# A change to a kernel

A Trainium2 kernel in Tile. Each change is traced through the code before it is run; then its result is given, and at the end why.

## The inputs

From the reference program:

~~~python
D_MODEL = 1024
BATCH = 1
SEQ = 512
DEPTH = 1
CHUNK = 64
N_META = 16
Q_BLOCK = 128
D_MIX = D_MODEL
FOX_HEADS = 8
FOX_HEAD_DIM = 64
FOX_WIDTH = FOX_HEADS * FOX_HEAD_DIM
HG_HEADS = 4
HG_EXPAND = 128
HG_HEAD_V = (D_MIX - FOX_WIDTH) // HG_HEADS
HG_K = HG_HEADS * HG_EXPAND
HG_V = HG_HEADS * HG_HEAD_V
D_FF = -(-8 * D_MODEL // (3 * 256)) * 256
EPS = 1e-6
MASK_VALUE = -1e30
LOG_F_MIN = -30.0
IN_SIZES = (FOX_WIDTH, FOX_WIDTH, FOX_WIDTH, FOX_HEADS, HG_K, HG_K, HG_V, HG_V)
IN_COLS = sum(IN_SIZES)
DEPTH_2 = 2
GRID_W = 64
CTX_LEN = 256
N_MIXERS = 2
HEAD_DIM = 64
DA_HEADS = D_MODEL // (2 * HEAD_DIM)
NA_HEADS = D_MODEL // HEAD_DIM
NA_WIN_ROWS = 8
NA_WIN_COLS = 16
D_FF_2 = ((8 * D_MODEL + 3 * 256 - 1) // (3 * 256)) * 256
ROPE_THETA = 10000.0
_drawn_inputs = setup_inputs
def setup_inputs(seed=0):
    out = dict(first_inputs(seed))
    for name, value in second_inputs(seed + 1).items():
        if name != "x":
            out[name + "_2"] = value
    return out
def setup_inputs(seed=0):
    import zlib
    import numpy as np
    out = dict(_drawn_inputs(seed))
    spreads = {}
    factors = {'norm_mix_w': 3.626,
     'hgrn_norm_w': 6.253,
     'norm_ffn_w': 4.3,
     'norm_final_w': 2.773,
     'norm_mix_2': 6.58,
     'norm_ffn_2': 3.185,
     'da_lambda_q1_2': 4.394,
     'da_lambda_k1_2': 8.0,
     'da_subln_2': 5.378,
     'na_rpb_2': 56.538,
     'norm_final_2': 8.144}
    for name, (base, spread) in spreads.items():
        noise = np.random.default_rng([zlib.crc32(name.encode()), seed]).standard_normal(out[name].shape)
        drawn = base * np.exp(spread * noise) if base else spread * noise
        out[name] = __import__('jax').numpy.asarray(drawn.astype(out[name].dtype))
    for name, factor in factors.items():
        out[name] = (out[name] * factor).astype(out[name].dtype)
    return out
~~~

## The kernel

This version passes the check below. Parts that the changes do not touch are left out, as marked.

~~~python
from contextlib import ExitStack
from itertools import chain
import numpy as np
import concourse.bass as bass
import concourse.tile as tile
from concourse import mybir
F32 = mybir.dt.float32
F32R = mybir.dt.float32r
BF16 = mybir.dt.bfloat16
U8 = mybir.dt.uint8
I32 = mybir.dt.int32
AF = mybir.ActivationFunctionType
ALU = mybir.AluOpType
AX = mybir.AxisListType
PSUM = bass.MemoryType.PSUM
DRAM = bass.MemoryType.DRAM
D = 1024
KT = D // 128
T = 512
NT = T // 128
CTX = 256
NM = 16
TM = NM + T
FF = 2816
FT = FF // 128
FH = FT // 2
EPS = 1e-6
FOX_H = 8
HG_H = 4
LEVELS = (64, 32, 16, 8, 4, 2)
FPARTS = (8, 7, 7)
LAM_INIT = 0.8 - 0.6 * float(np.exp(-0.3 * 0))
NAK = CTX + 5 * 128
AHEAD = 100
def f32(ap):
    return ap.bitcast(F32)
class Pool:
    def __init__(self, es, tc, name, bufs, space=None, side=None, **tags):
        kw = {"reuse_waits": "tile"} if space != DRAM else {}
        if space is not None:
            kw["space"] = space
        if side is not None:
            kw["side"] = side
        self.others = {}
        self.p, self.bufs, self.tags = es.enter_context(tc.tile_pool(name=name, bufs=bufs, **kw)), bufs, tags
    def tile(self, shape, dt, tag=None, name=None):
        tag = tag or name
        if tag in self.others:
            return self.others[tag].tile(shape, dt, tag, name)
        return self.p.tile(shape, dt, tag=tag, name=name, bufs=self.tags.get(tag, self.bufs))
class Kern:
    def __init__(self, ctx, tc, a, o):
        self.ctx, self.tc, self.nc, self.a, self.o = ctx, tc, tc.nc, a, o
        self.const = Pool(ctx, tc, "const", 1)
        self.dram = Pool(ctx, tc, "dram", 1, DRAM)
        self.xnp = Pool(ctx, tc, "xn", 16)
        self.wp = Pool(ctx, tc, "w", 2, wraw=3)
        self.ps = Pool(ctx, tc, "ps", 1, PSUM, acc=2)
        self.last = {}
        self.pss, self.wx, self.wturn, self.due, self.rest = None, None, 0, [], []
        ctx.callback(lambda: self.pss.close())
        self.tmp = Pool(ctx, tc, "tmp", 4)
        self.small = Pool(ctx, tc, "small", 4)
    def scores_psum(self, **tags):
        if self.pss is not None:
            self.pss.close()
        self.pss = ExitStack()
        p = Pool(self.pss, self.tc, "pss", 1, PSUM, **tags)
        self.ps.others = {t: p for t in tags}
    def load(self, pool, name, ap, dt=F32, shape=None, **kw):
        t = pool.tile(list(shape or ap.shape), dt, name=name, **kw)
        self.nc.sync.dma_start(t, ap)
        return t
    def mm(self, out, lhsT, rhs, start, stop):
        self.last["pe"] = self.nc.tensor.matmul(out, lhsT, rhs, start=start, stop=stop)
    def split_w(self, src, kt, cols, view=None, pool=None):
        nc = self.nc
        raw = self.wp.tile([128, kt, cols], F32, tag="wraw", name="wraw")
        nc.sync.dma_start(raw if view is None else view(raw), src)
        pool = pool or self.wp
        if self.wx is not None:
            self.wturn ^= 1
            pool = self.wx if self.wturn else self.wp
        hi = pool.tile([128, kt, cols], F32R, tag="whi", name="whi")
        lo = pool.tile([128, kt, cols], F32R, tag="wlo", name="wlo")
        with self.tc.high_priority(offset=AHEAD):
            nc.scalar.copy(hi, raw)
            nc.vector.tensor_tensor(out=lo, in0=raw, in1=f32(hi), op=ALU.subtract)
        return [hi[:, k] for k in range(kt)], [lo[:, k] for k in range(kt)]
    def mm3(self, out, wh, wl, xh, xl, first=True, last=True):
        n = len(wh)
        for k in range(n):
            self.mm(out, wh[k], xh[k], first and k == 0, False)
            self.mm(out, wh[k], xl[k], False, False)
            self.mm(out, wl[k], xh[k], False, last and k == n - 1)
    def mm3s(self, outs, xh, xl, together):
        n = len(xh)
        cuts = [slice(k, k + 1) for k in range(n)] if together else [slice(0, n)]
        for c in cuts:
            for out, wh, wl in outs:
                self.mm3(out, wh[c], wl[c], xh[c], xl[c], c.start == 0, c.stop == n)
    def split(self, hi, lo, src, scale=None):
        self.nc.scalar.copy(hi, src)
        return self.nc.vector.tensor_tensor(out=lo, in0=src, in1=f32(hi), op=ALU.subtract)
    def rsqrt(self, y, x):
        nc = self.nc
        u, p = (self.small.tile(list(x.shape), F32, tag=t, name=t) for t in ("rsq", "rsp"))
# ... lines 108 to 117 left out
    def mm_sum(self, out, tiles):
        for i, t in enumerate(tiles):
            self.mm(out, t, self.ones[:, 0:1], i == 0, i == len(tiles) - 1)
    def rstd_rows(self, psp, sq, n, count):
        nt = n // 128
        w = 128
        ps = psp.tile([128, 512], F32, tag="o", name="ps_ss")
        for i in range(nt):
            self.mm_sum(ps[:w, i:i + 1], [t[:, w * i:w * i + w] for t in sq])
        return self.rstd_bc(psp, ps[:w, :nt], w, nt, count)
    def rstd_bc(self, psp, ss, w, nt, count):
        nc, n = self.nc, w * nt
        ms = self.small.tile([w, nt], F32, tag="ms", name="ms")
        r = self.small.tile([w, nt], F32, tag="rstd", name="rstd")
        nc.vector.tensor_scalar(out=ms, in0=ss, scalar1=1.0 / count, scalar2=EPS, op0=ALU.mult, op1=ALU.add)
        self.rsqrt(r, ms)
        pb = psp.tile([128, 512], F32, tag="t", name="ps_rb")
        for i in range(nt):
            self.mm(pb[:, w * i:w * i + w], r[:, i:i + 1].broadcast_to([w, 128]), self.ident[:w, :w], True, True)
        return pb[:, :n]
    def add_sq(self, s, n, c0, c1):
        nc = self.nc
        for q, w in enumerate(s["sq"]):
            if n == 0 and c0 == 0:
                s["acc", q] = self.gp.tile([128, s["n"]], F32, tag=f"acc{q}{s['n']}", name="acc")
            if n >= KT - 2:
                t = s["sq", n, q, c0] = self.gp.tile([128, c1 - c0], F32, tag=f"sq{n}{q}{c1 - c0}", name="sq")
            else:
                t = s["acc", q][:, c0:c1] if n == 0 else self.gp.tile([128, c1 - c0], F32, tag="sq", name="sq")
            nc.scalar.activation(out=t, in_=s["h"][n][:, c0:c1], func=AF.Square, scale=D ** -0.5 if w is None else w[:, n:n + 1])
            if 0 < n < KT - 2:
                acc = s["acc", q][:, c0:c1]
                s["add"] = self.last["pool"] = nc.gpsimd.tensor_tensor(out=acc, in0=acc, in1=t, op=ALU.add)
    def seg_sq(self, seg, q=0):
        s, c0, c1 = seg
        return [s["acc", q][:, c0:c1]] + [s["sq", n, q, c0] for n in (KT - 2, KT - 1)]
    def norm_apply(self, hi, lo, h, rb, w, shift=None):
        nc = self.nc
        n = h.shape[-1]
        t = self.tmp.tile([128, n], F32, tag="t", name="nt")
        nc.vector.tensor_tensor(out=t, in0=h, in1=rb, op=ALU.mult)
        if shift is None:
            nc.scalar.activation(out=hi, in_=t, func=AF.Copy, scale=w)
            nc.vector.scalar_tensor_tensor(out=lo, in0=t, scalar=w, in1=f32(hi), op0=ALU.mult, op1=ALU.subtract)
        else:
            nc.scalar.activation(out=hi, in_=t, func=AF.Identity, scale=w, bias=shift)
            nc.vector.tensor_scalar(out=t, in0=t, scalar1=w, scalar2=shift, op0=ALU.mult, op1=ALU.add)
            nc.vector.tensor_tensor(out=lo, in0=t, in1=f32(hi), op=ALU.subtract)
    def setup(self):
# ... lines 167 to 169 left out
        self.identb = c.tile([128, 128], BF16, name="identb")
        nc.vector.tensor_copy(self.identb, self.ident)
        self.ones = c.tile([128, 1], F32, name="ones")
        nc.vector.memset(self.ones, 1.0)
        lam4 = self.load(self.tmp, "lam4", a["lam"], tag="t")
        lj = self.tmp.tile([128, 2, 64], F32, tag="t", name="lj")
        ls = self.small.tile([128, 4], F32, name="ls")
# ... lines 177 to 179 left out
        self.nlam = c.tile([128, 1], F32, name="nlam")
        nc.vector.tensor_tensor(out=self.nlam, in0=ls[:, 1:2], in1=ls[:, 0:1], op=ALU.subtract)
        nc.vector.tensor_scalar(out=self.nlam, in0=self.nlam, scalar1=-LAM_INIT, scalar2=None, op0=ALU.add)
        self.subw = c.tile([128, 1], F32, name="subw")
        nc.vector.tensor_scalar(out=self.subw, in0=self.cols[:, 77:78], scalar1=1.0 - LAM_INIT, scalar2=None, op0=ALU.mult)
        self.scores_psum(s=3, t=2)
    def xtile(self, name, n=TM):
        p = self.cxp if n == CTX else self.xnp
        return p.tile([128, n], F32R, tag="x", name=name)
    def proj_c(self, psp, src, xh, xl, spans, w=None):
        wh, wl = w or self.split_w(src, KT, 128)
        outs = []
        for c0, c1 in spans:
            ps = psp.tile([128, 512], F32, tag="acc", name="ps_proj")
            self.mm3(ps[:, :c1 - c0], wh, wl, [x[:, c0:c1] for x in xh], [x[:, c0:c1] for x in xl])
            outs.append((ps[:, :c1 - c0], c0, c1))
        return outs
    def proj_t(self, psp, src, w, xh, xl, tiles):
# ... lines 198 to 202 left out
        for ti, (t0, tn) in enumerate(tiles):
            ps = psp.tile([128, 512], F32, tag="acc", name="ps_v")
# ... lines 205 to 209 left out
    def block1_mix(self):
# ... lines 211 to 213 left out
        psp = self.ps
# ... lines 215 to 218 left out
        xt, hT = xp.tile([88, 6, D], F32, name="xt"), xp.tile([128, KT, TM], F32, name="hT")
        ws = []
        for i, (c0, c1) in enumerate(((0, 264), (264, TM))):
# ... lines 222 to 231 left out
        ss, rb = self.small.tile([88, 6], F32, tag="xss", name="xss"), []
        for i in range(2):
            for j in range(3 * i, 3 * i + 3):
                junk = xp.tile([88, D], F32, name=f"xj{j}")
# ... lines 236 to 246 left out
        full, lat = ((0, 264), (264, 528)), ((NM, TM),)
        proj = lambda i, spans: self.proj_c(psp, a["w_in_c"][i], xh, xl, spans)
        tiles = [(NM + 128 * i, 128) for i in range(NT)] + [(0, NM)]
# ... lines 250 to 252 left out
        self.of = [mp.tile([128, T], F32, name=f"of{k}") for k in range(KT)]
        vst = mp.tile([128, NT + 1, FOX_H, 2, 64], F32R, name="vst")
        ffl = mp.tile([128, NT + 1, 8], F32, name="ffl")
# ... lines 256 to 259 left out
        lbm = self.small.tile([128, 4], F32, name="lbm")
        nc.vector.tensor_tensor(out=lbm, in0=lbr, in1=lbr, op=ALU.subtract)
        lbe = self.small.tile([128, 4], F32, name="lbe")
        nc.scalar.activation(out=lbe, in_=lbm, func=AF.Exp)
        lbi = self.small.tile([128, 4], F32, name="lbi")
        nc.vector.reciprocal(out=lbi, in_=lbe)
        lbs = self.small.tile([128, 4], F32, name="lbs")
        nc.vector.tensor_tensor(out=lbs, in0=lbe, in1=lbi, op=ALU.mult)
        lb = bp.tile([128, 4], F32, name="lb")
        nc.vector.tensor_tensor(out=lb, in0=lbs, in1=lbs, op=ALU.subtract)
        oml = bp.tile([128, 4], F32, name="oml")
# ... lines 271 to 273 left out
        lmask = bp.tile([128, len(LEVELS) + 2, NT, 64], U8, name="lmask")
        nc.vector.tensor_copy(lmask, lmaskf.rearrange("p (l t) -> p l t", t=64)[:, :, None, :].broadcast_to([128, len(LEVELS) + 2, NT, 64]))
        hk, hb = [], []
        hlf = [bp.tile([128, TM], F32, name=f"hlf{h}") for h in range(HG_H)]
        hk = [bp.tile([128, TM], F32, name=f"hk{h}") for h in range(HG_H)]
        for hs, i, tag in (((0, 1), 0, "acc"), ((2,), 0, "s"), ((0, 1), 1, "s"), ((2,), 1, "acc"), ((3,), 0, "acc"), ((3,), 1, "s")):
# ... lines 280 to 282 left out
            pss = [psp.tile([128, 512], F32, tag=tag, name="ps_proj")[:, :c1 - c0] for h in hs]
# ... lines 284 to 294 left out
        def silu(i, scale):
            q = bp.tile([128, T], F32, name=f"hq{i}") if i < 2 * HG_H else ring.tile([128, T], F32, tag="hg", name="hg")
            for ps, c0, c1 in proj(i, lat):
                s = ring.tile([128, T], F32, tag="sg", name="sg")
                nc.scalar.activation(out=s, in_=ps, func=AF.Sigmoid)
                nc.vector.scalar_tensor_tensor(out=q, in0=s, scalar=scale, in1=ps, op0=ALU.mult, op1=ALU.mult)
            return q
        def decay(h):
            lf = hlf[h]
            nc.scalar.activation(out=lf, in_=lf, func=AF.Ln)
            nc.vector.tensor_scalar(out=lf, in0=lf, scalar1=-30.0, scalar2=None, op0=ALU.max)
            b = bp.tile([128, TM], F32, name=f"hb{h}")
            nc.vector.tensor_tensor_scan(out=b, data0=scanm, data1=lf, initial=0.0, op0=ALU.mult, op1=ALU.add)
            hb.append(b)
        hv = bp.tile([128, NT + 1, 512], F32, name="hv")
        def value(c):
            for ti, tn, ps in self.proj_t(psp, a["w_in_t"][c], 256, xh, xl, tiles):
                nc.scalar.copy(hv[:tn, ti, 256 * c:256 * c + 256], ps[:tn, :256])
        env = dict(ring=ring, psp=psp, lmask=lmask, blk=lambda t: t[:, NM:].rearrange("p (n t) -> p n t", t=128))
        hq, at = [], []
        def query(h):
            hq.append(silu(HG_H + h, 128 ** -0.5))
        def levels(h):
            at.append(self.hgrn_levels(env, hq[h], hk[h], hb[h], hlf[h]))
        def tail(h):
            self.hgrn_tail(h, env, at[h], hq[h], hk[h], hb[h], hv, lambda: silu(2 * HG_H + h, 1.0))
# ... lines 321 to 353 left out
        self.h1 = [rp.tile([128, T], F32, name=f"h{k}") for k in range(KT)]
# ... lines 355 to 357 left out
        fe = bp.tile([128, NT + 1, 8], F32, name="fe")
# ... lines 359 to 362 left out
        lfT = bp.tile([8, TM], F32, name="lfT")
        ps = psp.tile([128, 512], F32, tag="acc", name="ps_lf")
# ... lines 365 to 367 left out
        ps = psp.tile([128, 512], F32, tag="acc", name="ps_lfm")
        nc.tensor.transpose(ps[:8, :NM], ffl[:NM, NT], self.ident[:NM, :NM])
        nc.scalar.copy(lfT[:, :NM], ps[:8, :NM])
        one8 = bp.tile([8, TM], F32, name="one8")
        nc.gpsimd.memset(one8, 1.0)
        cT = bp.tile([8, TM], F32, name="cT")
        nc.vector.tensor_tensor_scan(out=cT, data0=one8, data1=lfT, initial=0.0, op0=ALU.mult, op1=ALU.add)
        nc.vector.tensor_scalar(out=cT, in0=cT, scalar1=-8.0, scalar2=None, op0=ALU.mult)
        cD = self.dram.tile([8, TM], F32, name="cD")
        nc.sync.dma_start(cD, cT)
        causal = self.load(bp, "causal", a["causal"])
        causalb = bp.tile([128, 128], BF16, name="causalb")
# ... lines 380 to 393 left out
    def fox_proj(self, p, env):
        nc, ring = self.nc, env["ring"]
        qt = ring.tile([128, 2, T], F32R, tag="qt", name="qt")
        kt = ring.tile([128, 2, TM], F32R, tag="kt", name="kt")
        for ps, c0, c1 in env["proj"](12 + 2 * p, env["full"]):
            self.split(kt[:, 0, c0:c1], kt[:, 1, c0:c1], ps)
        for ps, c0, c1 in env["proj"](13 + 2 * p, env["lat"]):
            self.split(qt[:, 0], qt[:, 1], ps)
        job = []
        for e, qk in enumerate(self.stack_qk(ring, qt, kt)):
            h = 2 * p + e
            cb = ring.tile([128, TM], F32, tag="cb", name="cb")
# ... lines 406 to 408 left out
    def stack_qk(self, ring, qt, kt, low=False):
        dma, out = self.nc.sync.dma_start, []
        for e in range(2):
            q = ring.tile([128, qt.shape[2]], F32R, tag="qs", name="qs")
            k = ring.tile([128, kt.shape[2]], F32R, tag="ks", name="ks")
# ... lines 414 to 417 left out
            if low and e:
                kl = ring.tile([64, kt.shape[2]], F32R, tag="kl", name="kl")
# ... lines 420 to 423 left out
        return out
    def mm_scores(self, out, qk, q, k, last=True):
        self.mm(out, qk[0][:, q], qk[1][:, k], True, False)
        self.mm(out, qk[2][:, q], qk[3][:, k], False, last)
    def fox_pair(self, job, env):
        nc = self.nc
        ring, psp = env["ring"], env["psp"]
        for h, qk, cb in job:
            p, e = divmod(h, 2)
            oT = self.of[p]
            pts = ring.tile([128, NT * NM + 128 * 10], F32, tag="foxp", name="foxp")
            pt = []
            for i in range(NT):
# ... lines 437 to 441 left out
                mx = self.small.tile([128, 2], F32, tag="fmx", name="fmx")
                for j, (c0, c1) in enumerate(zip(cuts, cuts[1:])):
                    ps = psp.tile([128, 512], F32, tag="s", name="ps_s")
# ... lines 445 to 450 left out
                st = self.small.tile([128, 3], F32, tag="fst", name="fst")
# ... lines 452 to 457 left out
            po = psp.tile([128, 512], F32, tag="o", name="ps_o")
            for j in [NT] + list(range(NT)):
                r, c0, i0 = (NM, 0, 0) if j == NT else (128, NM + 128 * j, j)
                tp = psp.tile([128, 512], F32, tag="t", name="ps_t")
                for i in range(i0, NT):
                    nc.tensor.transpose(tp[:r, 128 * i:128 * i + 128], pt[i][:, c0:c0 + r], self.ident)
                ph = ring.tile([128, T], F32R, tag="ph", name="ph")
                pl = ring.tile([128, T], F32R, tag="pl", name="pl")
# ... lines 466 to 473 left out
    def out_split(self, k):
        self.mh[k], self.ml[k] = self.xtile(f"mh{k}", T), self.xtile(f"ml{k}", T)
        v = lambda t: t.rearrange("p (c r) -> p c r", r=8)
        self.split(v(self.mh[k]), v(self.ml[k]), self.of[k].rearrange("p (r c) -> p c r", r=8))
    def hgrn_levels(self, env, q, k, b, lf):
        nc = self.nc
        ring, psp, blk = env["ring"], env["psp"], env["blk"]
        bB, qB, kB = blk(b), q.rearrange("p (n t) -> p n t", t=128), blk(k)
        at = ring.tile([128, NT, 128], F32, tag="at", name="at")
        nc.gpsimd.memset(at, 0.0)
        for lv, m in enumerate(LEVELS):
            ns = 64 // m
            b4, q4, k4 = (t.rearrange("p n (s u m) -> p (n s) u m", u=2, m=m) for t in (bB, qB, kB))
            e = ring.tile([128, NT * ns, 2, m], F32, tag="lv_e", name="lv_e")
# ... lines 488 to 491 left out
            qe = ring.tile([128, NT * ns, m], F32, tag="lv_q", name="lv_q")
            nc.vector.tensor_tensor(out=qe, in0=q4[:, :, 1], in1=e[:, :, 1], op=ALU.mult)
            ke = ring.tile([128, NT * ns, 2, m], F32, tag="lv_k", name="lv_k")
            nc.vector.tensor_tensor(out=ke, in0=k4, in1=e, op=ALU.mult)
            ps = psp.tile([128, 512], F32, tag="s", name="ps_a")
            kf = ke.rearrange("p a u m -> p (a u m)")
            qf = qe.rearrange("p a m -> p (a m)")
            for n in range(NT):
                self.mm(ps[:, 64 * n:64 * n + 64], kf[:, 128 * n:128 * n + 128], qf[:, 64 * n:64 * n + 64], True, True)
            a4 = at.rearrange("p n (s u m) -> p (n s) u m", u=2, m=m)
            v = lambda t: t.rearrange("p (s m) -> p s m", m=m)
            nc.vector.copy_predicated(out=a4[:, :, 1], mask=v(env["lmask"][:, lv].rearrange("p n t -> p (n t)")), data=v(ps[:, :256]))
        e = ring.tile([128, NT, 64, 2], F32, tag="lv_e", name="lv_e2")
# ... lines 505 to 507 left out
        qe = ring.tile([128, NT, 64, 2], F32, tag="lv_q", name="lv_q2")
        ke = ring.tile([128, NT, 64, 2], F32, tag="lv_k", name="lv_k2")
# ... lines 510 to 514 left out
        ps = psp.tile([128, 512], F32, tag="s", name="ps_a2")
        for n in range(NT):
            fl = lambda t: t[:, n].rearrange("p s u -> p (s u)")
            self.mm(ps[:, 128 * n:128 * n + 128], fl(ke), fl(qe), True, True)
        half = lambda t: t.rearrange("p n (u t) -> p u n t", u=2)
        nc.vector.copy_predicated(out=half(at), mask=env["lmask"][:, -2:], data=half(ps.rearrange("p (n t) -> p n t", t=128)))
        return at
    def hgrn_tail(self, h, env, at, q, k, b, hv, gate):
        nc = self.nc
        ring, psp, blk = env["ring"], env["psp"], env["blk"]
        vs = slice(128 * h, 128 * h + 128)
        bB = blk(b)
        kd = ring.tile([128, TM], F32, tag="kd", name="kd")
# ... lines 528 to 532 left out
        qd = ring.tile([128, T], F32, tag="qd", name="qd")
        nc.scalar.activation(out=qd, in_=b[:, NM:], func=AF.Exp)
        dec = self.small.tile([128, NT], F32, tag="dec", name="dec")
        nc.vector.tensor_copy(dec, qd.rearrange("p (n t) -> p n t", t=128)[:, :, 127])
        nc.vector.tensor_tensor(out=qd, in0=qd, in1=q, op=ALU.mult)
        tp = psp.tile([128, 512], F32, tag="t", name="ps_kt")
# ... lines 539 to 541 left out
        ktk = ring.tile([128, 512], F32, tag="ktk", name="ktk")
        nc.scalar.copy(ktk[:, :384], tp[:, :384])
        nc.scalar.copy(ktk[:NM, 384:], tp[:NM, 384:])
        su = psp.tile([128, 512], F32, tag="t", name="ps_su")
        self.mm(su[:, 384:512], ktk[:NM, 384:512], hv[:NM, NT, vs], True, True)
        for n in range(NT - 1):
            self.mm(su[:, 128 * n:128 * n + 128], ktk[:, 128 * n:128 * n + 128], hv[:, n, vs], True, True)
        st = ring.tile([128, NT, 128], F32, tag="st", name="st")
        nc.vector.tensor_copy(st[:, 0], su[:, 384:512])
# ... lines 551 to 553 left out
        po = psp.tile([128, 512], F32, tag="o", name="ps_ho")
        for n in range(NT):
            s = slice(128 * n, 128 * n + 128)
            self.mm(po[:, s], hv[:, n, vs], at[:, n], True, False)
            self.mm(po[:, s], st[:, n], qd[:, s], False, True)
        oh = self.of[4 + h]
        nc.scalar.copy(oh, po)
        sq = self.tmp.tile([128, T], F32, tag="t", name="hsq")
# ... lines 562 to 566 left out
    def res_a(self, psp, src, k0, segs):
        ks = [(k0 + k) % KT for k in range(6)]
        cuts = ((k0, KT), (0, k0 - 2)) if k0 else ((0, 6),)
        for n in range(KT):
            w = [self.split_w(src[n, :, c0:c1], c1 - c0, 128) for c0, c1 in cuts]
            wh, wl = ([t for x in w for t in x[u]] for u in range(2))
            for s, c0, c1 in segs:
                ps = psp.tile([128, 512], F32, tag="acc", name="ps_res")[:, :c1 - c0]
                self.mm3(ps, wh, wl, [s["oh"][k][:, c0:c1] for k in ks], [s["ol"][k][:, c0:c1] for k in ks])
                self.add_res(s, n, ps, c0, c1)
    def res_b(self, psp, src, k0, segs, after):
        ks = [(k0 + 6) % KT, (k0 + 7) % KT]
        w = [self.split_w(src[4 * i:4 * i + 4, :, ks[0]:ks[0] + 2].rearrange("n p k c -> p n k c"), KT, 128,
                          lambda t: t.rearrange("p (n k) c -> p n k c", k=2)) for i in range(2)]
        for s, c0, c1 in segs:
            for n in range(KT):
                wh, wl = (x[2 * (n % 4):2 * (n % 4) + 2] for x in w[n // 4])
                ps = psp.tile([128, 512], F32, tag="acc", name="ps_res")[:, :c1 - c0]
                self.mm3(ps, wh, wl, [s["oh"][k][:, c0:c1] for k in ks], [s["ol"][k][:, c0:c1] for k in ks])
                self.add_res(s, n, ps, c0, c1)
                self.add_sq(s, n, c0, c1)
            after((s, c0, c1))
    def add_res(self, s, n, ps, c0, c1):
        nc, h = self.nc, s["h"][n][:, c0:c1]
        if s["gate"] is None:
            nc.vector.tensor_tensor(out=h, in0=h, in1=ps, op=ALU.add)
        else:
            nc.vector.scalar_tensor_tensor(out=h, in0=ps, scalar=s["gate"][:, n:n + 1], in1=h, op0=ALU.mult, op1=ALU.add)
    def ffn(self, psp, parts, pool, wgu, wdn, segs, first, held, last, after, side=iter(())):
        nc = self.nc
        f0 = 0
        for part, kt in enumerate(parts):
            hp = pool(part)
            fh, fl = {}, {}
            for j in range(kt):
                wg = self.split_w(wgu[f0 + j, 0], KT, 128)
                wu = self.split_w(wgu[f0 + j, 1], KT, 128)
                for s, c0, c1 in (segs if part + j else first):
                    x = lambda q: [t[:, c0:c1] for t in s[q]]
                    pg = psp.tile([128, 512], F32, tag="acc", name="ps_g")[:, :c1 - c0]
                    pu = psp.tile([128, 512], F32, tag="s", name="ps_u")[:, :c1 - c0]
                    self.mm3s([(pg, *wg), (pu, *wu)], x("xh"), x("xl"), part + j == 0)
                    n, i = s["n"], (s["n"], j)
                    if i not in fh:
                        fh[i] = hp.tile([128, n], F32R, tag=f"fh{n}", name="fh")
                        fl[i] = hp.tile([128, n], F32R, tag=f"fl{n}", name="fl")
                    g = self.gp.tile([128, n], F32, tag=f"g{n}", name="g")[:, :c1 - c0]
                    self.last["act"] = nc.scalar.activation(out=g, in_=pg, func=AF.Silu)
                    nc.vector.tensor_tensor(out=g, in0=g, in1=pu, op=ALU.mult)
                    self.last["dve"] = self.split(fh[i][:, c0:c1], fl[i][:, c0:c1], g)
                if f0 + j > 0:
                    with self.behind():
                        next(side, None)
            end = part == len(parts) - 1
            n0 = KT - held if end else KT
            for ns, over in [((n,), segs) for n in range(n0)] + [(tuple(range(n0, KT)), last)] * end:
                w = [self.split_w(wdn[part][n], kt, 128) for n in ns]
                for s, c0, c1 in over:
                    for n, (wh, wl) in zip(ns, w):
                        ps = psp.tile([128, 512], F32, tag="acc", name="ps_d")[:, :c1 - c0]
                        self.mm3(ps, wh, wl, *([t[s["n"], j][:, c0:c1] for j in range(kt)] for t in (fh, fl)))
                        self.add_res(s, n, ps, c0, c1)
                        if end:
                            self.add_sq(s, n, c0, c1)
                    if len(ns) > 1:
                        after((s, c0, c1))
            f0 += kt
    def behind(self):
        es = ExitStack()
        for i in self.last.values():
            es.enter_context(self.tc.issue_after(i.ins))
        return es
    def norm_x(self, psp, seg, w, shift, late=False):
        s, c0, c1 = seg
        rb = self.rstd_rows(psp, self.seg_sq(seg), c1 - c0, 1)
        if self.due:
            self.norm_tiles(*self.due.pop(0))
        self.due.append((seg, rb, w, shift, range(6 if late else KT)))
        if late:
            self.rest.append((seg, rb, w, shift, range(6, KT)))
    def norm_tiles(self, seg, rb, w, shift, ks):
        s, c0, c1 = seg
        nh, nl = s.setdefault("nh", []), s.setdefault("nl", [])
        for k in ks:
            if len(nh) == k:
                nh.append(self.xtile(f"nh{k}", s["n"]))
                nl.append(self.xtile(f"nl{k}", s["n"]))
            self.norm_apply(nh[k][:, c0:c1], nl[k][:, c0:c1], s["h"][k][:, c0:c1], rb, w[:, k:k + 1],
                            None if shift is None else shift[:, k:k + 1])
    def norm_done(self, *streams):
        for x in self.due + self.rest:
            self.norm_tiles(*x)
        self.due, self.rest = [], []
        for s in streams:
            s["xh"], s["xl"] = s.pop("nh"), s.pop("nl")
    def block1_ffn(self):
        nc, a, tc = self.nc, self.a, self.tc
        self.cxp = Pool(self.ctx, tc, "cxn", 16, side="right")
        es = ExitStack()
        psp = self.ps
        self.gp = Pool(self.res1, tc, "b1g", 2, acc0512=1, acc1512=1, acc0256=1)
        hp = Pool(es, tc, "b1f", 11, side="right")
        s = self.s1
        whole, halves = [(s, 0, T)], [(s, 0, 256), (s, 256, T)]
        self.res_b(psp, a["w_out_c"], 4, halves, lambda seg: self.norm_x(psp, seg, self.cols[:, 8:16], None, late=True))
        self.norm_done(s)
        aes = ExitStack()
        side = chain(self.ada_job(aes, 0, "right"), self.ctx_norm(aes))
        wes = ExitStack()
        def pool(part):
            if part == 2:
                with self.behind():
                    for _ in side:
                        pass
                aes.close()
                self.wx = Pool(wes, tc, "wx", 2, side="right")
            return hp
        self.h2d = self.dram.tile([KT, 128, T], F32, name="h2d")
        wfd = self.const.tile([128, 8], F32, name="wfd")
        nc.vector.tensor_scalar(out=wfd, in0=self.cols[:, 16:24], scalar1=D ** -0.5, scalar2=None, op0=ALU.mult)
        self.seam, s["sq"] = [], (None, wfd)
        self.ffn(psp, FPARTS, pool, a["w_gu1"], [a[f"w_dn1_{p}"] for p in range(3)], whole, halves, 4, halves,
                 lambda seg: self.block_seam(psp, seg), side)
        wes.close()
        self.wx = None
# ... lines 692 to 698 left out
    def block_seam(self, psp, seg):
        nc = self.nc
        s, c0, c1 = seg
        n, nt = c1 - c0, (c1 - c0) // 128
        wf = self.cols[:, 16:24]
        if not self.due:
            self.wseam = self.const.tile([128, 8], F32, name="wseam")
            nc.vector.tensor_tensor(out=self.wseam, in0=wf, in1=self.amod(0, 0, 1, 24), op=ALU.mult)
        ps = psp.tile([128, 512], F32, tag="o", name="ps_ss")
        for i in range(nt):
            for j in range(2):
                self.mm_sum(ps[:, nt * j + i:nt * j + i + 1], [t[:, 128 * i:128 * i + 128] for t in self.seg_sq(seg, j)])
        ms = self.small.tile([128, 2, nt], F32, tag="seam_ms", name="seam_ms")
        r = self.small.tile([128, 2, nt], F32, tag="seam_r", name="seam_r")
# ... lines 713 to 715 left out
        pb = psp.tile([128, 2, n], F32, tag="t", name="ps_rb")
# ... lines 717 to 722 left out
        rows = self.gp.tile([128, n], F32, tag="rows", name="rows")
        nc.scalar.copy(rows, pb[:, 0])
        def res():
            for k in range(KT):
                t = self.gp.tile([128, n], F32, tag="h2", name="h2")
                nc.gpsimd.tensor_tensor(out=t, in0=s["h"][k][:, c0:c1], in1=rows, op=ALU.mult)
                nc.gpsimd.tensor_scalar(out=t, in0=t, scalar1=wf[:, k:k + 1], scalar2=None, op0=ALU.mult)
                nc.gpsimd.dma_start(self.h2d[k, :, c0:c1], t)
        self.seam.append(res)
    def mod(self, layer, cond, which):
        return self.mods[layer, cond][:, 8 * which:8 * which + 8]
    def amod(self, layer, cond, which, wcol):
        nc = self.nc
        t = self.const.tile([128, 8], F32, name=f"am{layer}{cond}{which}")
        nc.vector.scalar_tensor_tensor(out=t, in0=self.mod(layer, cond, which), scalar=1.0, in1=self.cols[:, wcol:wcol + 8], op0=ALU.add, op1=ALU.mult)
        return t
    def ada_setup(self):
        nc, a, c = self.nc, self.a, self.const
        self.ada_b = self.load(c, "ada_b", a["ada_b"])
        self.mods = {(l, i): c.tile([128, 48], F32, name=f"mod{l}{i}") for l in range(2) for i in range(2)}
    def ada_job(self, es, layer, side):
        nc, a = self.nc, self.a
        pool = Pool(es, self.tc, f"ada{layer}", 1, side=side, adaw=3 - layer)
        conds = []
        for i in range(2):
            t = pool.tile([128, D], F32, name=f"cond{i}")
# ... lines 749 to 751 left out
        for t in range(48):
            w = pool.tile([128, D], F32, tag="adaw", name="adaw")
            nc.sync.dma_start(w, a["ada_w"][layer, t])
            for cond in range(2):
                if cond and layer and t >= 16:
                    continue
                junk = pool.tile([128, D], BF16, tag="junk", name="junk")
                nc.vector.tensor_tensor_reduce(out=junk, in0=w, in1=conds[cond], scale=1.0, scalar=0.0, op0=ALU.mult,
                                               op1=ALU.add, accum_out=self.mods[layer, cond][:, t:t + 1])
            if t % 3 == 2:
                yield
        for cond in range(2):
            n = 16 if cond and layer else 48
            m = self.mods[layer, cond][:, :n]
            nc.vector.tensor_tensor(out=m, in0=m, in1=self.ada_b[:, 48 * layer:48 * layer + n], op=ALU.add)
        yield
    def ctx_norm(self, es):
        nc = self.nc
        p = Pool(es, self.tc, "l0c", 1, side="right")
        s = self.ctx0 = dict(n=CTX, sq=(None,))
        s["h"] = [p.tile([128, CTX], F32, name=f"c{k}") for k in range(KT)]
        for k in range(KT):
            nc.sync.dma_start(s["h"][k], self.a["ctxT"][:, k])
        for k in range(KT):
            self.add_sq(s, k, 0, CTX)
        self.norm_x(self.ps, (s, 0, CTX), self.amod(0, 1, 1, 24), self.mod(0, 1, 0))
        self.norm_done(s)
        yield
    def layer0(self):
        nc, a, tc = self.nc, self.a, self.tc
        lat, ctx = dict(n=T, xh=self.x0[0], xl=self.x0[1], sq=(None,)), self.ctx0
        es = ExitStack()
        psp = self.ps
        ees = ExitStack()
        early = Pool(ees, tc, "l0e", 1, side="right", qs=2, ks=2, rw=2)
        rope = self.load(early, "rope", a["rope"])
        ring = Pool(es, tc, "l0r", 1, qs=2, ks=2, v=3, pm=2, of=3)
# ... lines 789 to 791 left out
        od = self.dram.tile([6, 128, CTX + T], F32, name="od")
        def out_split(h, o):
            for st, c0 in ((ctx, 0), (lat, CTX)):
                n = st["n"]
                st["oh"][h], st["ol"][h] = self.xtile(f"oh{h}", n), self.xtile(f"ol{h}", n)
                if o is None:
                    t = self.tmp.tile([128, n], F32, tag="t", name="od")
                    nc.gpsimd.dma_start(t, od[h, :, c0:c0 + n])
                else:
                    t = o[:, c0:c0 + n]
                self.split(st["oh"][h], st["ol"][h], t)
# ... lines 803 to 809 left out
        ees.close()
        hes = ExitStack()
        hl = Pool(hes, tc, "hl", 1, side="right")
        lat["h"] = [hl.tile([128, T], F32, name=f"hl{k}") for k in range(KT)]
        ctx["h"] = [hl.tile([128, CTX], F32, name=f"hc{k}") for k in range(KT)]
# ... lines 815 to 822 left out
        out_split(7, o)
        lat["gate"], ctx["gate"] = self.mod(0, 0, 2), self.mod(0, 1, 2)
        segs = [(ctx, 0, CTX), (lat, 0, T)]
        w1 = [self.amod(0, st is ctx, 4, 53) for st, _, _ in segs]
        def after(seg, layer, w, which, late):
            cond = seg[0] is ctx
            self.norm_x(psp, seg, w[1 - cond], self.mod(layer, cond, which), late)
        self.res_a(psp, a["da_wo"], 0, segs)
        es.close()
        self.scores_psum(s=3, t=2)
        es = ExitStack()
        self.gp = Pool(hes, tc, "l0g", 2, side="right", acc0512=1, acc0256=1, sq60512=1, sq60256=1, sq70512=1, sq70256=1)
        hp = Pool(es, tc, "l0f", 9)
        self.res_b(psp, a["da_wo"], 0, segs, lambda seg: after(seg, 0, w1, 3, True))
        self.norm_done(lat, ctx)
        lat["gate"], ctx["gate"] = self.mod(0, 0, 5), self.mod(0, 1, 5)
        aes = ExitStack()
        side = self.ada_job(aes, 1, "left")
        w2 = []
        def pool(part):
            if part == 2:
                with self.behind():
                    for _ in side:
                        pass
                w2.extend(self.amod(1, st is ctx, 1, 32) for st, _, _ in segs)
            return hp
        self.ffn(psp, FPARTS, pool, a["w_gu2"][0], [a[f"w_dn2_{p}"][0] for p in range(3)], segs, segs, 2, segs,
                 lambda seg: after(seg, 1, w2, 0, False), side)
        aes.close()
        self.norm_done(lat, ctx)
        self.h3d = self.dram.tile([KT, 128, T], F32, name="h3d")
        for k in range(KT):
            nc.gpsimd.dma_start(self.h3d[k], lat["h"][k])
        lat["gate"] = self.mod(1, 0, 2)
        self.lat, self.cx = lat, ctx
        es.close()
        hes.close()
    def da_proj(self, h, env):
        nc, a = self.nc, self.a
        psp, ring, early, lat, ctx = (env[x] for x in ("psp", "ring", "early", "lat", "ctx"))
# ... lines 863 to 865 left out
        for u in range(2):
            wh, wl = self.split_w(a["da_qk"][h, u], KT, 128)
            pt = (mine if u else early).tile([128, 2, CTX + T], F32R, tag="kt" if u else "qt", name="qk")
            pc = psp.tile([128, 512], F32, tag="acc", name="ps_qc")[:, :CTX]
            self.mm3(pc, wh, wl, ctx["xh"], ctx["xl"])
            self.split(pt[:, 0, :CTX], pt[:, 1, :CTX], pc)
            pl = psp.tile([128, 512], F32, tag="acc", name="ps_ql")
            self.mm3(pl, wh, wl, lat["xh"], lat["xl"])
            xs = early.tile([128, T], F32, tag="rw", name="rw")
            for d in range(0, 128, 32):
                nc.scalar.copy(xs[d:d + 32], pl[d ^ 32:(d ^ 32) + 32])
            ta = self.tmp.tile([128, T], F32, tag="t", name="ta")
            nc.vector.tensor_tensor(out=ta, in0=pl, in1=cos, op=ALU.mult)
            nc.vector.tensor_tensor(out=xs, in0=xs, in1=sin, op=ALU.mult)
            nc.vector.tensor_tensor(out=ta, in0=ta, in1=xs, op=ALU.add)
            self.split(pt[:, 0, CTX:], pt[:, 1, CTX:], ta)
            qk.append(pt)
        qk = self.stack_qk(mine, *qk, low=True)
        if h % 2 == 0:
            wh, wl = [], []
# ... lines 886 to 889 left out
            self.da_vs = vs = [ring.tile([128, 6, 2, 128], F32R, tag="v", name="v") for _ in range(2)]
            for ti in range(0, 6, 2):
                ps = psp.tile([128, 2, 256], F32, tag="acc", name="ps_v")
                for tj in range(2):
                    sr, t0 = (ctx, 128 * tj) if ti < 2 else (lat, 128 * (ti + tj) - CTX)
                    for k in range(KT):
                        xh, xl = (sr[x][k][:, t0:t0 + 128] for x in ("xh", "xl"))
# ... lines 897 to 902 left out
    def da_head(self, hd, env):
        nc = self.nc
        psp, ring = env["psp"], env["ring"]
        qk, v = hd
        o = ring.tile([128, CTX + T], F32, tag="of", name="of")
        sm = self.small.tile([128, 2, 6], F32, tag="dsum", name="dsum")
        for q0 in range(0, CTX + T, 256):
            nkt = 2 if q0 == 0 else 6
            nk = 128 * nkt
            pth = ring.tile([128, 6, 256], F32R, tag="pth", name="pth")
            ptl = ring.tile([128, 6, 256], F32R, tag="ptl", name="ptl")
            for i0, ni in ((0, 2),) if q0 == 0 else ((0, 1), (1, 1)):
                qt = q0 // 128 + i0
                sc = psp.tile([128, 3 * 512], F32, tag="s3", name="ps_sc")
                pm = ring.tile([128, 2 * (CTX + T)], F32, tag="pm", name="pm")
                maps = [(i, m) for i in range(ni) for m in range(2)]
                n = len(maps) * nk
                for x, (i, m) in enumerate(maps):
                    c0, c1 = x * nk, (x + 1) * nk
                    cuts = [c0] + [c for c in (512, 1024) if c0 < c < c1] + [c1]
                    for b0, b1 in zip(cuts, cuts[1:]):
                        self.mm_scores(sc[:, b0:b1], qk[m], slice(128 * (qt + i), 128 * (qt + i) + 128), slice(b0 - c0, b1 - c0))
                mx = self.small.tile([128, 4], F32, tag="dmx", name="dmx")[:, :len(maps)]
                nc.vector.tensor_reduce(out=mx, in_=sc[:, :n].rearrange("p (x k) -> p x k", k=nk), axis=AX.X, op=ALU.max)
                nc.vector.tensor_scalar(out=mx, in0=mx, scalar1=-0.125, scalar2=None, op0=ALU.mult)
                for x, (i, m) in enumerate(maps):
                    c = slice(x * nk, (x + 1) * nk)
                    nc.scalar.activation(out=pm[:, c], in_=sc[:, c], func=AF.Exp, scale=0.125, bias=mx[:, x:x + 1],
                                         accum_out=sm[:, m, qt + i:qt + i + 1])
                w = self.small.tile([128, 2], F32, tag="dw", name="dw")[:, :ni]
                nc.vector.reciprocal(out=w, in_=sm[:, 1, qt:qt + ni])
                nc.vector.scalar_tensor_tensor(out=w, in0=w, scalar=self.nlam, in1=sm[:, 0, qt:qt + ni], op0=ALU.mult, op1=ALU.mult)
                tp = psp.tile([128, 6, 128], F32, tag="t2", name="ps_t")
# ... lines 936 to 943 left out
            po = psp.tile([128, 512], F32, tag="o", name="ps_o")[:, :256]
# ... lines 945 to 950 left out
    def da_norm(self, o, s, env):
        nc, psp = self.nc, env["psp"]
        sq = env["ring"].tile([128, CTX + T], F32, tag="osq", name="osq")
        nc.scalar.activation(out=sq, in_=o, func=AF.Square)
        ps = psp.tile([128, 512], F32, tag="o", name="ps_ss")
        for i in range(6):
            self.mm(ps[:, i:i + 1], sq[:, 128 * i:128 * i + 128], self.ones[:, 0:1], True, True)
        ms = self.small.tile([128, 6], F32, tag="dms", name="dms")
        r = self.small.tile([128, 6], F32, tag="drstd", name="drstd")
# ... lines 960 to 962 left out
        pb = psp.tile([128, 6, 128], F32, tag="t2", name="ps_rb")
# ... lines 964 to 966 left out
    def layer1(self):
        nc, a, tc = self.nc, self.a, self.tc
        lat, ctx = self.lat, self.cx
        es = ExitStack()
        psp = self.ps
        od = self.dram.tile([6, 128, T], F32, name="od1")
# ... lines 973 to 978 left out
        for u, x in enumerate(("xh", "xl")):
            for k in range(KT):
                t = early.tile([128, 128], F32R, name=f"e{x}{k}")
# ... lines 982 to 984 left out
        def out_split(p, o):
            if o is None:
                o = self.tmp.tile([128, T], F32, tag="t", name="od")
                nc.gpsimd.dma_start(o, od[p])
            lat["oh"][p], lat["ol"][p] = self.xtile(f"oh{p}", T), self.xtile(f"ol{p}", T)
            self.split(lat["oh"][p], lat["ol"][p], o)
# ... lines 991 to 997 left out
        hes = ExitStack()
        hl = Pool(hes, tc, "hl1", 1)
        lat["h"] = [hl.tile([128, T], F32, name=f"hm{k}") for k in range(KT)]
# ... lines 1001 to 1009 left out
        self.gp = Pool(hes, tc, "l1g", 2, acc0512=1)
# ... lines 1011 to 1019 left out
    def final(self, seg):
        nc = self.nc
        s, c0, c1 = seg
        rb = self.rstd_rows(self.ps, self.seg_sq(seg), c1 - c0, 1)
        for k in range(KT):
            t = self.tmp.tile([128, c1 - c0], F32, tag="t", name="fin")
            nc.vector.scalar_tensor_tensor(out=t, in0=s["h"][k][:, c0:c1], scalar=self.cols[:, 69 + k:70 + k], in1=rb, op0=ALU.mult, op1=ALU.mult)
            nc.sync.dma_start(self.o[k, :, c0:c1], t)
    def na_proj(self, p, env):
        nc, a = self.nc, self.a
        psp, ring, lat, ctx = env["psp"], env["ring"], env["lat"], env["ctx"]
        mine = ring if p % 2 else env["early"]
        qt = mine.tile([128, 2, T], F32R, tag="qt", name="qt")
        wh, wl = self.split_w(a["na_qk"][p, 0], KT, 128)
        ps = psp.tile([128, 512], F32, tag="acc", name="ps_q")
# ... lines 1035 to 1037 left out
        kt = mine.tile([128, 2, NAK], F32R, tag="kt", name="kt")
        wh, wl = self.split_w(a["na_qk"][p, 1], KT, 128)
        ps = psp.tile([128, 512], F32, tag="acc", name="ps_k")
# ... lines 1041 to 1046 left out
        pc = psp.tile([128, 512], F32, tag="acc", name="ps_kc")[:, :CTX]
# ... lines 1048 to 1050 left out
        if p % 2 == 0:
# ... lines 1052 to 1056 left out
            vs = [ring.tile([128, 6, 2, 2, 64], F32R, tag="v", name="v") for _ in range(2)]
            self.na_vs = vs
            for ti in range(6):
                st = ctx if ti < 2 else lat
                if ti % 2 == 0:
                    ps = psp.tile([128, 2, 256], F32, tag="acc", name="ps_v")
# ... lines 1063 to 1080 left out
    def na_pair(self, job, env):
        nc, a = self.nc, self.a
        psp, ring, lat = env["psp"], env["ring"], env["lat"]
        p, qk, v = job
        oT = ring.tile([128, T], F32, tag="of", name="of")
        for e in range(2):
            h = 2 * p + e
            bias = ring.tile([128, 5, 256], F32, tag="bias", name="bias")
            nc.gpsimd.memset(bias[:, 0], 0.0)
            nc.sync.dma_start(bias[:, 1:5], a["na_bias"][h])
            pth = ring.tile([128, NT, 4, 128], F32R, tag="pth", name="pth")
            ptl = ring.tile([128, NT, 4, 128], F32R, tag="ptl", name="ptl")
            for i in range(NT):
                ps = psp.tile([128, 512], F32, tag="s", name="ps_s")
                pt = ring.tile([128, 512], F32, tag="pt", name="pt")
# ... lines 1096 to 1099 left out
                st = self.small.tile([128, 3], F32, tag="nst", name="nst")
# ... lines 1101 to 1107 left out
                tp = psp.tile([128, 4, 128], F32, tag="t", name="ps_t")
# ... lines 1109 to 1111 left out
            po = psp.tile([128, NT, 128], F32, tag="o", name="ps_o")
# ... lines 1113 to 1127 left out
def cmaj(w, n=128):
    k, c = w.shape
    return np.ascontiguousarray(w.reshape(k // 128, 128, c // n, n).transpose(2, 1, 0, 3))
def colv(v):
    return np.ascontiguousarray(np.asarray(v).reshape(-1, 128).T)
def tmaj(x):
    return np.ascontiguousarray(x.T.reshape(KT, 128, -1).transpose(1, 0, 2))
def layout(x, meta, norm_mix_w, w_in, fox_f_bias, hgrn_lb_raw, hgrn_norm_w, w_out, norm_ffn_w,
# ... lines 1136 to 1139 left out
    A = {}
# ... lines 1141 to 1171 left out
    def gu(g, u):
        return np.ascontiguousarray(np.stack([cmaj(g), cmaj(u)], 1))
    def dn(w):
        out, f0 = [], 0
        for kt in FPARTS:
            out.append(cmaj(w[128 * f0:128 * (f0 + kt)]))
            f0 += kt
        return out
# ... lines 1180 to 1204 left out
    A["rope"] = np.ascontiguousarray(np.stack([np.tile(np.cos(ang), (4, 1)), np.tile(np.repeat([-1, 1], 32), 2)[:, None] * np.tile(np.sin(ang), (4, 1))], 1).astype(np.float32))
# ... lines 1206 to 1223 left out
def kernel(**inputs):
# ... lines 1225 to 1228 left out
    a = {n: nc.dram_tensor(n, v.shape, mybir.dt.from_np(v.dtype), kind="ExternalInput").ap() for n, v in arrays.items()}
    out = nc.dram_tensor("out", (KT, 128, T), F32, kind="ExternalOutput").ap()
# ... lines 1231 to 1242 left out
~~~

## The check

Each version is built for the chip and then run in the instruction-level simulator with its race detector on. The run must end, and the outputs must be finite and agree with the reference within bounds. A version can fail by a data race, a semaphore race, a deadlock, NaN or inf, wrong values, a read of memory that it has not written, or a refusal by the build. The simulator fills memory that was never written with NaN and refuses most reads of bytes that still belong to an earlier tile. Tile gives a tile its slot at its first write; tiles of one tag take their slots in the order in which the code first writes them, while other ready work may be reordered; a deadlock over slots is found when the kernel is built.

## Change 1, to the kernel above

~~~diff
--- before.py
+++ after.py
@@ -578,14 +578,16 @@
         ks = [(k0 + 6) % KT, (k0 + 7) % KT]
         w = [self.split_w(src[4 * i:4 * i + 4, :, ks[0]:ks[0] + 2].rearrange("n p k c -> p n k c"), KT, 128,
                           lambda t: t.rearrange("p (n k) c -> p n k c", k=2)) for i in range(2)]
-        for s, c0, c1 in segs:
+        for i, (s, c0, c1) in enumerate(segs):
             for n in range(KT):
+                if i and n == 1:
+                    after(segs[i - 1])
                 wh, wl = (x[2 * (n % 4):2 * (n % 4) + 2] for x in w[n // 4])
                 ps = psp.tile([128, 512], F32, tag="acc", name="ps_res")[:, :c1 - c0]
                 self.mm3(ps, wh, wl, [s["oh"][k][:, c0:c1] for k in ks], [s["ol"][k][:, c0:c1] for k in ks])
                 self.add_res(s, n, ps, c0, c1)
                 self.add_sq(s, n, c0, c1)
-            after((s, c0, c1))
+        after(segs[-1])
     def add_res(self, s, n, ps, c0, c1):
         nc, h = self.nc, s["h"][n][:, c0:c1]
         if s["gate"] is None:
@@ -621,15 +623,17 @@
             n0 = KT - held if end else KT
             for ns, over in [((n,), segs) for n in range(n0)] + [(tuple(range(n0, KT)), last)] * end:
                 w = [self.split_w(wdn[part][n], kt, 128) for n in ns]
-                for s, c0, c1 in over:
+                for i, (s, c0, c1) in enumerate(over):
                     for n, (wh, wl) in zip(ns, w):
+                        if len(ns) > 1 and i and n == n0 + 1:
+                            after(over[i - 1])
                         ps = psp.tile([128, 512], F32, tag="acc", name="ps_d")[:, :c1 - c0]
                         self.mm3(ps, wh, wl, *([t[s["n"], j][:, c0:c1] for j in range(kt)] for t in (fh, fl)))
                         self.add_res(s, n, ps, c0, c1)
                         if end:
                             self.add_sq(s, n, c0, c1)
-                    if len(ns) > 1:
-                        after((s, c0, c1))
+                if len(ns) > 1:
+                    after(over[-1])
             f0 += kt
     def behind(self):
         es = ExitStack()
@@ -823,6 +827,7 @@
         out_split(7, o)
         lat["gate"], ctx["gate"] = self.mod(0, 0, 2), self.mod(0, 1, 2)
         segs = [(ctx, 0, CTX), (lat, 0, T)]
+        thirds = [(ctx, 0, CTX), (lat, 0, 256), (lat, 256, T)]
         w1 = [self.amod(0, st is ctx, 4, 53) for st, _, _ in segs]
         def after(seg, layer, w, which, late):
             cond = seg[0] is ctx
@@ -831,9 +836,9 @@
         es.close()
         self.scores_psum(s=3, t=2)
         es = ExitStack()
-        self.gp = Pool(hes, tc, "l0g", 2, side="right", acc0512=1, acc0256=1, sq60512=1, sq60256=1, sq70512=1, sq70256=1)
+        self.gp = Pool(hes, tc, "l0g", 2, side="right", acc0512=1, acc0256=1)
         hp = Pool(es, tc, "l0f", 9)
-        self.res_b(psp, a["da_wo"], 0, segs, lambda seg: after(seg, 0, w1, 3, True))
+        self.res_b(psp, a["da_wo"], 0, thirds, lambda seg: after(seg, 0, w1, 3, True))
         self.norm_done(lat, ctx)
         lat["gate"], ctx["gate"] = self.mod(0, 0, 5), self.mod(0, 1, 5)
         aes = ExitStack()
@@ -846,7 +851,7 @@
                         pass
                 w2.extend(self.amod(1, st is ctx, 1, 32) for st, _, _ in segs)
             return hp
-        self.ffn(psp, FPARTS, pool, a["w_gu2"][0], [a[f"w_dn2_{p}"][0] for p in range(3)], segs, segs, 2, segs,
+        self.ffn(psp, FPARTS, pool, a["w_gu2"][0], [a[f"w_dn2_{p}"][0] for p in range(3)], segs, thirds, 2, thirds,
                  lambda seg: after(seg, 1, w2, 0, False), side)
         aes.close()
         self.norm_done(lat, ctx)
~~~

### Trace

1. The diff, in order.
- `res_b`: the loop gains `enumerate`; `after(segs[i - 1])` moves to trip `n == 1` of the next segment, and the last call comes after the loops. It touches the PSUM tags `acc`, `o`, `t` and the `gp` tags `acc*`, `sq*`.
- `ffn`: the same deferral in the held down-projection (`n == n0 + 1`), with the last call after the loop.
- `layer0`: new list `thirds`, which cuts lat into 0:256 and 256:512.
- `l0g`: the explicit single-buffer counts of `sq60512, sq60256, sq70512, sq70256` go, so any such tag gets 2.
- `res_b` in `layer0` takes `thirds` with `late=True`.
- `ffn` in `layer0` takes `thirds` as `first` and `last`, with `late=False`.

2. Name shadowing. Does the new `i` collide? In `res_b` the other `i` sits in a list comprehension with its own scope. In `ffn`, `n, i = s["n"], (s["n"], j)` is in the gate/up loop, finished before the down loop rebinds `i`. Inside the new loop nothing rebinds it. `over[i - 1]` at i=1 is `over[0]`, at i=2 `over[1]`, then `over[-1]`: each segment once, in order. With `len(ns) == 1` no call is made, as before. Closed.

3. Keys of the squares in `add_sq` for `thirds`. The ctx dict has n=256 and allocates tag `acc0256` at c0=0. Lat allocates `acc0512` at n=0, c0=0; for c0=256 the condition `c0 == 0` is false and `s["acc", q][:, 256:512]` of the same tile is written. `seg_sq` reads the same columns and the keys `("sq", n, q, c0)`, which differ by c0 or dict. Every byte has a writer.

4. Slots of `sq60256`: ctx, lat-low and lat-high are three tiles over 2 slots. Lat-high's n=6 square needs ctx's slot. Ctx's reads are the `mm_sum` matmuls of `after(ctx)`, traced at lat-low, n=1, before lat-high begins. They need no later square. This closes, and likewise for `sq70256`. Space falls: formerly these four tags took 2+1+2+1 = 6 KiB per partition, now two 256-wide tags at 2 slots take 4 KiB.

5. Block 1 with the deferred call: halves are (0,256) and (256,512). The first `norm_x` is traced at half two, n=1, the second at the end. It makes two `pb` tiles of tag `t`. Does `t` suffice? `setup` ends in `self.scores_psum(s=3, t=2)`; what `block1_mix` changes later is not fully printed. The number of held row-broadcast tiles there is two, unchanged by the diff. `block_seam` is partly left out; its call order by segment is unchanged.

6. `ffn` in `layer0`, first trip: `thirds` with part+j = 0. `fh[(512, 0)]` is allocated at lat-low only and lat-high fills columns 256:512 of it. `mm3s` interleaves `pg` and `pu`, which lie in different tiles and so different banks; each opens its own group once. The down projection reads `[:, c0:c1]` of full tiles. Closed.

7. The row broadcasts in `res_b` of `layer0`. How many live `pb` tiles does `thirds` ask for? `rstd_bc` does `pb = psp.tile([128, 512], F32, tag="t", name="ps_rb")`. `Pool.tile` sends `t` to `pss`, just opened by `self.scores_psum(s=3, t=2)`: two slots, A and B. PSUM holds acc 2 + o 1 + s 3 + t 2 = 8 banks, all of them.
- `after(ctx)` (lat-low, n=1): rb_ctx is written into A. `due` is empty. Then `self.due.append(... range(6))` and, as `late`, `self.rest.append(... range(6, KT))`. Rb_ctx stays wanted for k=6,7.
- `after(lat-low)` (lat-high, n=1): rb_low is written into B. `due.pop(0)` traces the ctx tiles k=0..5, which read A. Now `due` = [low], `rest` = [ctx, low].
- `after(lat-high)` (end): rb_high needs a slot. A still has the readers ctx k=6,7; B has readers low k=0..5 and 6,7. Then low k=0..5 is traced, and `due` = [high], `rest` = [ctx, low, high].

8. Can A's last readers run before rb_high is written? They are traced in `norm_done`: `for x in self.due + self.rest`. The order is high k=0..5, then ctx k=6,7, then low k=6,7, then high k=6,7. Each `norm_apply` takes `t = self.tmp.tile([128, n], F32, tag="t", name="nt")`, and its first write is `nc.vector.tensor_tensor(out=t, in0=h, in1=rb, op=ALU.mult)`. Tiles of one tag are first written in code order, so ctx k=6's `nt` follows the six `nt` tiles of high. Those multiply by rb_high.
- rb_high's matmul waits for slot A (or B).
- Slot A frees only after ctx k=6,7 has read rb_ctx.
- ctx k=6's multiply comes after high k=0's multiply in the tmp tag.
- high k=0's multiply waits for rb_high's matmul.
The ring is closed. B does not help: its readers low k=6,7 are later still in the same tag.

9. Could rescheduling of ready work break the ring? Other work may be reordered, but not the first writes within tag `t` of `tmp`, and four slots there do not alter that order. Could rb_high overwrite A early and give a stale read instead? A release depends on all accessors of the tile, including those traced later, so the write waits rather than clobbers. The old version had two segments here (ctx, lat), so two broadcasts filled A and B and no third was asked for; that explains the count 2.

10. The later `ffn` with `thirds`: `late=False`, so `rest` stays empty. rb_high takes A, whose readers ctx k=0..7 were all traced at `after(lat-low)`, before it. No ring there. The fault is confined to the late call.

11. The weights: `w1` has two entries, indexed by `1 - cond`: ctx (cond True) gives index 0, lat gives 1, matching `segs`. The three-element list does not index it. Closed.

12. Weighing: the deferral, the squares, the accumulator slices and the second call hold. The third `ps_rb` with `late=True` against `t=2` meets a cyclic wait on every schedule that keeps tag order, and a slot deadlock is found while the kernel is built, before any value is computed. The forecast is a deadlock over the PSUM tag `t` in the `res_b` of `layer0`.

Verdict before the run: it deadlocks (chance of passing: 3 in 100).

### Result

The version deadlocked.

~~~text
DeadlockException: Deadlock detected!
Tile adaw_12255 (needed by I-12256, InstDMACopy from kernel.py::758) is waiting for a slot of tag 'adaw' (without tag= or offset=, a tile's tag is its name) of pool 'ada1' (bufs=2); all of that tag's slots are held by adaw_12243, adaw_12249.
Tile whi_12110 (needed by I-12112, InstTensorCopy from kernel.py::87) is waiting for a slot of tag 'whi' (without tag= or offset=, a tile's tag is its name) of pool 'w' (bufs=2); all of that tag's slots are held by whi_11929, whi_11935.
Tile wraw_12267 (needed by I-12268, InstDMACopy from kernel.py::79) is waiting for a slot of tag 'wraw' (without tag= or offset=, a tile's tag is its name) of pool 'w' (bufs=3); all of that tag's slots are held by wraw_12108, wraw_12114, wraw_12261.
Tile ps_rb_11814 (needed by I-11815, InstMatmult from kernel.py::75) is waiting for a slot of tag 't' of pool 'pss' (bufs=2); all of that tag's slots are held by ps_rb_11565, ps_rb_11673.
If the tiles on a line above must be live at the same time, raise bufs= for their tag or give some of them another tag.
  line 1236, in kernel: with tile.TileContext(nc) as tc:
~~~

## Trying a fix

Steps 7 and 8 found this ring: ps_rb_11814 is the third broadcast, and ps_rb_11565 and ps_rb_11673 hold both slots of tag 't' in 'pss' (bufs=2). A third slot is needed; with all 8 banks full, one is taken from s. Waits on 'adaw', 'whi' and 'wraw' likely follow from it.

~~~diff
--- before.py
+++ after.py
@@ -835,5 +835,5 @@
         self.res_a(psp, a["da_wo"], 0, segs)
         es.close()
-        self.scores_psum(s=3, t=2)
+        self.scores_psum(s=2, t=3)
         es = ExitStack()
         self.gp = Pool(hes, tc, "l0g", 2, side="right", acc0512=1, acc0256=1)
~~~

Three broadcasts then have three slots, so the high half's matmul no longer waits for ctx k=6,7. PSUM stays at acc 2 + o 1 + s 2 + t 3 = 8 banks. Each gate/up trip needs only one live ps_u, so two s slots suffice. The remaining risk is a second fault in the later thirds, or left-out layer1 code that counts on s=3; both look small. Chance of passing: 90 in 100.

The patched version passed the check.

The run confirms that three `t` slots beside two `s` slots let every remaining tile be placed, and that the version passes; it was not run on a chip. The patch does not touch `adaw`, `whi` or `wraw`, and their waits are gone with it, so they followed from the wait on `t`. The run does not isolate the `tmp` link. That a third slot is "needed" is too strong: tracing the ctx tiles k=6,7 ahead of high's tiles in `norm_done` would also open the ring of steps 7 and 8; that was not run. The patch cures the fault and keeps the whole change. It gives up one `s` slot, so a third `ps_u` cannot be live. The forecast's remark on `layer1` rested on left-out lines.

## Why change 1 failed

The deciding rule is stated with the check: tiles of one tag are first written in code order, and a slot is given at the first write. The build therefore deadlocks when all slots of a tag are held by tiles whose remaining readers are kept behind work that needs the tag's next tile. A reader that is only traced later, and that nothing holds back, can still run first. Before the change, `segs` held only ctx and lat, so the late `res_b` had two broadcasts for two slots, and no order of readers could close a ring.

On a chip. The build stops while the instructions are being ordered, so no program exists and nothing reaches a chip.

The trace in hindsight. Steps 7 and 8 decide the case, and they hold. The result confirms that the third `ps_rb` never gets a slot; it does not name the `tmp` tag of step 8, which is read from the code. Step 5 rested partly on left-out lines of `block1_mix` and `block_seam`. The checks of squares and accumulators are borne out by the patched version, which keeps those lines. With three `t` slots it does not test step 10's clearance of the `late=False` call on two, which follows from the code. No second fault showed.

To carry over. When a segment loop is cut finer and some consumers of a per-segment PSUM tile are deferred to the end, count the tiles still wanted at each new allocation against the tag's slots. Then check whether anything, such as another tag's write order or a data dependency, keeps the deferred readers after work that needs the new tile.
